# A change to a kernel

A Trainium2 kernel in Tile for eight cores. Each change is traced through the code before it is run; then its result is given, and at the end why.

## The inputs

From the reference program:

~~~python
D_MODEL = 1024
BATCH = 1
SEQ = 256
DEPTH = 1
N_MIXERS = 2
ATT_HEADS = 8
ATT_HEAD_DIM = D_MODEL // ATT_HEADS
MOBA_BLOCK = 256
MOBA_TOPK = 3
MOBA_QUERY_CHUNK = 32
MLSTM_HEADS = 8
MLSTM_DV = D_MODEL // MLSTM_HEADS
MLSTM_DQK = MLSTM_DV // 2
MLSTM_CHUNK = 64
GATE_SOFTCAP = 15.0
D_FF = 4 * D_MODEL
RMS_EPS = 1e-6
N_ATTN_LAYERS = (DEPTH + N_MIXERS - 1) // N_MIXERS
N_MLSTM_LAYERS = DEPTH // N_MIXERS
kernel_name = "hybrid_moba_mlstm_sandwich_block"
_drawn_inputs = setup_float32
def setup_float32(seed: int = 0) -> dict:
    key = jax.random.key(0)
    ks = jax.random.split(key, 16)
    f32 = jnp.float32
    def dense(k, shape):
        return jax.random.normal(k, shape, f32) * shape[-2] ** -0.5
    def gain(k, shape):
        return 1.0 + 0.05 * jax.random.normal(k, shape, f32)
    H = MLSTM_HEADS
    mlstm_in = 2 * H * MLSTM_DQK + 2 * H * MLSTM_DV + 2 * H
    i_bias = 0.1 * jax.random.normal(ks[13], (N_MLSTM_LAYERS, H), f32)
    f_bias = 3.0 + 0.5 * jax.random.normal(ks[14], (N_MLSTM_LAYERS, H), f32)
    return {
        "x": jax.random.normal(ks[0], (BATCH, SEQ, D_MODEL), f32),
        "norm_mix_pre": gain(ks[1], (DEPTH, D_MODEL)),
        "norm_mix_post": gain(ks[2], (DEPTH, D_MODEL)),
        "norm_ffn_pre": gain(ks[3], (DEPTH, D_MODEL)),
        "norm_ffn_post": gain(ks[4], (DEPTH, D_MODEL)),
        "w_up": dense(ks[5], (DEPTH, D_MODEL, D_FF)),
        "w_down": dense(ks[6], (DEPTH, D_FF, D_MODEL)),
        "attn_w_qkv": dense(ks[7], (N_ATTN_LAYERS, D_MODEL, 3 * ATT_HEADS * ATT_HEAD_DIM)),
        "attn_w_o": dense(ks[8], (N_ATTN_LAYERS, ATT_HEADS * ATT_HEAD_DIM, D_MODEL)),
        "mlstm_w_in": dense(ks[9], (N_MLSTM_LAYERS, D_MODEL, mlstm_in)),
        "mlstm_b_gates": jnp.concatenate([i_bias, f_bias], axis=-1),
        "mlstm_norm_h": gain(ks[10], (N_MLSTM_LAYERS, H * MLSTM_DV)),
        "mlstm_w_out": dense(ks[11], (N_MLSTM_LAYERS, H * MLSTM_DV, D_MODEL)),
    }
def setup_float32(seed=0):
    import zlib
    import numpy as np
    out = dict(_drawn_inputs(seed))
    spreads = {}
    factors = {}
    for name, (base, spread) in spreads.items():
        noise = np.random.default_rng([zlib.crc32(name.encode()), seed]).standard_normal(out[name].shape)
        drawn = base * np.exp(spread * noise) if base else spread * noise
        out[name] = __import__('jax').numpy.asarray(drawn.astype(out[name].dtype))
    for name, factor in factors.items():
        out[name] = (out[name] * factor).astype(out[name].dtype)
    return out
def setup_inputs():
    return {k: jnp.asarray(v).astype(jnp.bfloat16) for k, v in setup_float32(0).items()}
~~~

## The kernel

This version passes the check below.

~~~python
import ml_dtypes
import numpy as np
from concourse import bass, mybir
from concourse.kernels.custom_comms.operand import DstId, remote_transfer
from concourse.libnrt import PhysicalAddress
from concourse.replica_groups import get_dma_mask_from_physical, logical_to_physical_core_id
BF16 = mybir.dt.bfloat16
F32 = mybir.dt.float32
I32 = mybir.dt.int32
ALU = mybir.AluOpType
ACT = mybir.ActivationFunctionType
AX = mybir.AxisListType
ENG = mybir.EngineType
EPS = 1e-6
NEG = -1e30
GROUPS = [list(range(8))]
OUT = 10
def input_shard_spec():
    every = ("core_a", "core_b", "hbm")
    return {
        "w_up": (None, None, every),
        "w_down": (None, every, None),
        "attn_w_o": (None, every, None),
    }
def share(mask, c, n):
    engines = [e for e in range(16) if mask >> e & 1]
    return sum(1 << e for e in engines[c::n])
def kernel(tc, ins, outs):
    nc = tc.nc
    x, out = ins["x"][0], outs[0][0]
    wqkv, wo = ins["attn_w_qkv"][0], ins["attn_w_o"][0]
    wup, wdown = ins["w_up"][0], ins["w_down"][0]
    slopes = nc.inline_tensor(
        np.exp2(-np.arange(1, 9)).astype(ml_dtypes.bfloat16).reshape(8, 1), name="slopes"
    )
    with (
        tc.sbuf_pool(name="sb", bufs=1) as sb,
        tc.psum_pool(name="psa", bufs=4) as psa,
        tc.psum_pool(name="psb", bufs=3) as psb,
        tc.psum_pool(name="psw", bufs=1) as psw,
    ):
        u_all = [[sb.tile([128, 512], BF16, name=f"u_all{t}{d}") for d in range(2)] for t in range(2)]
        hT_all = [[sb.tile([128, 8, 16 * n], BF16, name=f"hT_all{t}{n}") for n in (2, 6)] for t in range(2)]
        y_all = [[sb.tile([128, n], BF16, name=f"y_all{t}{i}") for i, n in enumerate(ns)]
                 for t, ns in enumerate(((512, 512), (512, 256, 128, 128)))]
        out_all = [sb.tile([128, n, 512], BF16, name=f"out_all{i}") for i, n in enumerate((2, 1, 1))]
        warm = sb.tile([128, 512], BF16, name="warm")
        nc.vector.memset(warm[:], 0.0)
        with (
            tc.collective(
                replica_groups=GROUPS,
                sems=OUT + 3,
                shared_outs=[t[:] for t in (*u_all[0], *u_all[1], *hT_all[0], *hT_all[1], *y_all[0], *y_all[1], *out_all)],
            ) as cc,
            tc.manual_schedule(engines={ENG.PE, ENG.Activation, ENG.DVE, ENG.SP}),
        ):
            x_sb = [sb.tile([128, 2, 512], BF16, name=f"x_sb{i}") for i in range(2)]
            xr = x.rearrange("(tt p) d -> p tt d", p=128)
            wq_sb = [sb.tile([128, 8, 128], BF16, name=f"wq{j}") for j in range(3)]
            wq_r = wqkv.rearrange("(h p k) (j c) -> p h k j c", h=2, k=4, j=3)
            g1 = sb.tile([128, 2, 4], BF16, name="g1")
            sl = sb.tile([128, 1], BF16, name="sl")
            nc.vector.memset(sl[:], 0.0)
            xo = [sb.tile([128, 128], BF16, name=f"xo{t}") for t in range(2)]
            wo_sb = sb.tile([128, 1024], BF16, name="wo_sb")
            wup_sb = [sb.tile([128, n, 512], BF16, name=f"wup{n}") for n in (6, 2)]
            wdn_sb = [sb.tile([128, 4, n], BF16, name=f"wdn{i}") for i, n in enumerate((256, 256, 512))]
            gains = [sb.tile([128, 128], BF16, name=n) for n in ("gpost", "gfpre")]
            gpost, gfpre = gains
            nc.sync.dma_start(out=x_sb[0][:], in_=xr[:, :, :512])
            nc.scalar.dma_start(out=g1[:], in_=ins["norm_mix_pre"][0].rearrange("(h p k) -> p h k", h=2, k=4))
            nc.scalar.dma_start(out=x_sb[1][:], in_=xr[:, :, 512:])
            nc.scalar.preload_act_table_set("natural_log_exp_and_others")
            pid = nc.sync.partition_id()
            for j in range(3):
                for hf in range(2):
                    ks = slice(4 * hf, 4 * hf + 4)
                    nc.sync.dma_start(out=wq_sb[j][:, ks], in_=wq_r[:, hf, :, j, bass.ds(pid * 128, 128)])
                    if (j, hf) == (1, 0):
                        nc.sync.dma_start(out=sl[0:1, :], in_=slopes[bass.ds(pid, 1), :])
            nc.sync.dma_start(out=wo_sb[:], in_=wo)
            wup_r = wup.rearrange("(k q) f -> q k f", q=128)
            for k in range(0, 4, 2):
                nc.sync.dma_start(out=wup_sb[0][:, k:k + 2], in_=wup_r[:, k:k + 2])
            xo_r = x.rearrange("(u t) (e j) -> u e t j", u=2, e=8)
            for tt in range(2):
                nc.sync.dma_start(out=xo[tt][:], in_=xo_r[tt, :, bass.ds(pid * 16, 16), :])
            def load_gain(dst, name):
                nc.sync.dma_start(
                    out=dst[:],
                    in_=ins[name][0:1, :].rearrange("o (e j) -> e o j", e=8).broadcast_to([8, 16, 128]))
            load_gain(gpost, "norm_mix_post")
            load_gain(gfpre, "norm_ffn_pre")
            wdn_r = wdown.rearrange("(p c) d -> p c d", c=4)
            wps = psw.tile([128, 512], F32, name="wps")
            def fill(n, cols=256):
                for _ in range(n):
                    nc.tensor.matmul(wps[:, :cols], warm[:, :128], warm[:, :cols], start=True, stop=True)
            dif = sb.tile([128, 128], F32, name="dif")
            nc.gpsimd.iota(dif[:], pattern=[[1, 128]], base=0, channel_multiplier=-1,
                           allow_small_or_imprecise_dtypes=True)
            ident = sb.tile([128, 128], BF16, name="ident")
            nc.vector.tensor_single_scalar(ident[:], dif[:], 0.0, ALU.is_equal)
            identf = sb.tile([128, 128], F32, name="identf")
            nc.vector.tensor_single_scalar(identf[:], dif[:], 0.0, ALU.is_equal)
            ones = sb.tile([128, 128], BF16, name="ones")
            nc.vector.memset(ones[:], 1.0)
            epsb = sb.tile([128, 1], F32, name="epsb")
            nc.vector.memset(epsb[:], EPS)
            dsc = sb.tile([128, 2, 256], F32, name="dsc")
            dist = sb.tile([128, 2, 256], BF16, name="dist")
            for tt in range(2):
                n = 128 * (tt + 1)
                nc.gpsimd.iota(dsc[:, tt, :n], pattern=[[1, n]], base=-128 * tt, channel_multiplier=-1,
                               allow_small_or_imprecise_dtypes=True)
                nc.gpsimd.affine_select(out=dist[:, tt, :n], in_=dsc[:, tt, :n], compare_op=ALU.is_ge, fill=NEG,
                                        base=128 * tt, pattern=[[-1, n]], channel_multiplier=1)
            dscT = sb.tile([128, 128], F32, name="dscT")
            distT = sb.tile([128, 2, 128], BF16, name="distT")
            nc.gpsimd.iota(dscT[:], pattern=[[-1, 128]], base=0, channel_multiplier=1,
                           allow_small_or_imprecise_dtypes=True)
            nc.gpsimd.affine_select(out=distT[:, 1], in_=dscT[:], compare_op=ALU.is_ge, fill=NEG,
                                    base=0, pattern=[[1, 128]], channel_multiplier=-1)
            nc.gpsimd.iota(distT[:, 0], pattern=[[-1, 128]], base=-128, channel_multiplier=1,
                           allow_small_or_imprecise_dtypes=True)
            dii = sb.tile([128, 128], I32, name="dii")
            nc.gpsimd.iota(dii[:], pattern=[[1, 128]], base=0, channel_multiplier=-1)
            dii2 = sb.tile([128, 64, 2], I32, name="dii2")
            nc.gpsimd.iota(dii2[:], pattern=[[2, 64], [0, 2]], base=1, channel_multiplier=-1)
            bsum2 = sb.tile([128, 64, 2], F32, name="bsum2")
            dm31 = sb.tile([128, 64, 2], I32, name="dm31")
            bsump = sb.tile([128, 128], BF16, name="bsump")
            sel2 = sb.tile([128, 2, 16, 2], BF16, name="sel2")
            bsum = sb.tile([128, 128], F32, name="bsum")
            bsumb = sb.tile([128, 128], BF16, name="bsumb")
            dm15 = sb.tile([128, 128], I32, name="dm15")
            sel = sb.tile([128, 2, 32], BF16, name="sel")
            epsl = sb.tile([128, 1], F32, name="epsl")
            nc.vector.memset(epsl[:], EPS * 2.0 ** 40)
            dmask = sb.tile([128, 128], F32, name="dmask")
            nc.vector.tensor_scalar(dmask[:], identf[:], 31.5, -32.0, ALU.mult, ALU.add)
            F32R = mybir.dt.float32r
            def token_sum(dst, groups, rows):
                nc.tensor.matmul(dst, groups.bitcast(F32R), rows.bitcast(F32R), start=True, stop=True)
            def rsqrt_mean(dst, src, scratch, bias):
                nc.scalar.activation(scratch, src, ACT.Ln, bias=bias, scale=1.0 / 1024)
                nc.scalar.activation(dst, scratch, ACT.Exp, scale=-0.5)
            fill(5, 512)
            ss = sb.tile([128, 4], F32, name="ss")
            junk = sb.tile([128, 2, 1024], BF16, name="junk")
            g1f = sb.tile([128, 8], F32, name="g1f")
            xTp = [sb.tile([128, 2, 256], BF16, name=f"xT{k}") for k in range(4)]
            xT = [xTp[k // 2][:, k % 2] for k in range(8)]
            xview = [t[:].rearrange("p t (q k) -> p t k q", k=4) for t in x_sb]
            pts = [psa.tile([128, 2, 256], F32, name="pt", tag="a") for _ in range(4)]
            pt7 = psb.tile([128, 256], F32, name="pt7", tag="b")
            def transpose(ks):
                for k in ks:
                    for tt in range(2):
                        dst = pt7[:] if k == 7 else pts[k // 2][:, k % 2]
                        nc.tensor.matmul(dst[:, tt * 128:(tt + 1) * 128], xview[k // 4][:, tt, k % 4], ident[:],
                                         start=True, stop=True)
            def stat_act(tt, hf):
                nc.scalar.activation(junk[:, tt, 512 * hf:512 * hf + 512], x_sb[hf][:, tt],
                                     ACT.Square, scale=1.0 / 32, accum_out=ss[:, 2 * tt:2 * tt + 1])
            def stat_dve(tt, hf):
                nc.vector.tensor_tensor_reduce(
                    junk[:, tt, 512 * hf:512 * hf + 512], x_sb[hf][:, tt],
                    x_sb[hf][:, tt], 1.0, 1024 * EPS, ALU.mult, ALU.add,
                    accum_out=ss[:, 2 * tt + 1:2 * tt + 2])
            def evac_act(k):
                nc.scalar.activation(xT[k], pts[k // 2][:, k % 2], ACT.Copy, scale=g1f[:, k:k + 1])
            def evac_dve(k):
                nc.vector.tensor_tensor(xTp[k // 2][:], pts[k // 2][:],
                                        g1[:, k // 4, k % 4:k % 4 + 2].unsqueeze(2).broadcast_to([128, 2, 256]), ALU.mult)
            transpose(range(4))
            transpose(range(4, 8))
            stat_act(1, 0)
            stat_dve(0, 0)
            nc.gpsimd.tensor_copy(g1f[:], g1[:].rearrange("p h k -> p (h k)"))
            evac_dve(0)
            stat_act(0, 1)
            evac_act(2)
            evac_act(3)
            stat_dve(1, 1)
            evac_dve(4)
            rstd = sb.tile([128, 4], F32, name="rstd")
            sident = sb.tile([128, 128], BF16, name="sident")
            for tt in range(2):
                nc.scalar.activation(rstd[:, 2 + tt:3 + tt], ss[:, 2 * tt + 1:2 * tt + 2], ACT.Ln,
                                     bias=ss[:, 2 * tt:2 * tt + 1], scale=1.0 / 1024)
            rstb = sb.tile([128, 2, 2], BF16, name="rstb")
            nc.scalar.activation(rstd[:, 0:2], rstd[:, 2:4], ACT.Exp, scale=-0.5)
            nc.scalar.activation(rstb[:, 0], rstd[:, 2:4], ACT.Exp, scale=-0.5)
            evac_act(6)
            nc.vector.tensor_scalar(xT[7], pt7[:], g1f[:, 7:8], None, ALU.mult)
            nc.vector.tensor_tensor(rstb[:, 1], rstd[:, 0:2], rstb[:, 0], ALU.subtract)
            nc.vector.tensor_single_scalar(dm15[:], dii[:], 15, ALU.bitwise_and)
            nc.vector.memset(sel[:], 0.0)
            nc.vector.tensor_single_scalar(bsum[:], dm15[:], 0, ALU.is_equal)
            qps = psb.tile([128, 256], F32, name="qps", tag="b")
            kps = [psb.tile([128, 128], F32, name=f"kps{t}", tag="b") for t in range(2)]
            rps = wps[:, :256]
            sc1 = psa.tile([128, 256], F32, name="sc1", tag="a")
            sc0 = psa.tile([128, 128], F32, name="sc0", tag="a")
            st1 = psa.tile([128, 2, 128], F32, name="st1", tag="a")
            st0 = psa.tile([128, 128], F32, name="st0", tag="a")
            def query(ks):
                for k in ks:
                    nc.tensor.matmul(qps[:], wq_sb[0][:, k], xT[k], start=k == 0, stop=k == 6)
            query((0, 1, 2, 3))
            query((4, 5))
            def key(hf, tt):
                for k in range(4 * hf, 4 * hf + 4):
                    nc.tensor.matmul(kps[tt][:], wq_sb[1][:, k], xT[k][:, tt * 128:(tt + 1) * 128],
                                     start=k == 0, stop=k == 7)
            key(0, 0)
            slps = psb.tile([128, 1], F32, name="slps", tag="b")
            nc.tensor.matmul(slps[:], ones[:], sl[:], start=True, stop=True)
            nc.vector.tensor_scalar(sident[:], ident[:], slps[:], None, ALU.mult)
            for tt in range(2):
                for hl in range(2):
                    nc.tensor.matmul(rps[:, tt * 128:(tt + 1) * 128],
                                     rstb[:, hl, tt:tt + 1].broadcast_to([128, 128]),
                                     ident[:], start=hl == 0, stop=hl == 1)
            query((7, 6))
            key(0, 1)
            key(1, 0)
            key(1, 1)
            nc.tensor.matmul(sc0[:], sident[:], dist[:, 0, :128], start=True, stop=False)
            nc.tensor.matmul(st0[:], sident[:], distT[:, 1], start=True, stop=False)
            rB = sb.tile([128, 256], F32, name="rB")
            nc.scalar.copy(rB[:], rps)
            qT = sb.tile([128, 256], BF16, name="qT")
            kT = sb.tile([128, 256], BF16, name="kT")
            v = sb.tile([128, 2, 128], BF16, name="v")
            nc.vector.scalar_tensor_tensor(qT[:], qps[:], 128.0 ** -0.5, rB[:], ALU.mult, ALU.mult)
            for tt in range(2):
                ts = slice(128 * tt, 128 * tt + 128)
                nc.vector.tensor_tensor(kT[:, ts], kps[tt][:], rB[:, ts], ALU.mult)
            vps = [psb.tile([128, 128], F32, name=f"vps{t}", tag="b") for t in range(2)]
            def value(tt, ks):
                for k in ks:
                    nc.tensor.matmul(vps[tt][:], xT[k][:, tt * 128:(tt + 1) * 128], wq_sb[2][:, k],
                                     start=k == 0, stop=k == 7)
            value(0, range(4))
            nc.tensor.matmul(sc0[:], qT[:, :128], kT[:, :128], start=False, stop=True)
            nc.tensor.matmul(st0[:], kT[:, :128], qT[:, :128], start=False, stop=False)
            nc.tensor.matmul(sc1[:], sident[:], dist[:, 1], start=True, stop=False)
            nc.tensor.matmul(st1[:], sident[:], distT[:], start=True, stop=False)
            nc.tensor.matmul(sc1[:], qT[:, 128:], kT[:], start=False, stop=True)
            value(0, range(4, 8))
            pT = wup_sb[1][:].rearrange("p k (a b) -> p (k a) b", b=128)
            nmax = sb.tile([128, 2], BF16, name="nmax")
            for tt, sc in ((0, sc0), (1, sc1)):
                if tt == 1:
                    nc.vector.tensor_copy(bsumb[:], bsum[:])
                    for j in range(2):
                        nc.vector.tensor_single_scalar(
                            sel[:, j, 16 * j:16 * j + 16], dm15[:, 16 * j:16 * j + 16], 0, ALU.is_equal)
                    nc.vector.tensor_scalar(v[:, 0], vps[0][:], rstd[:, 0:1], None, ALU.mult)
                nc.vector.tensor_reduce(nmax[:, tt:tt + 1], sc[:], AX.X, ALU.max, negate=True)
            nm = [nmax[:, tt:tt + 1].broadcast_to([128, 128]) for tt in range(2)]
            nc.tensor.matmul(st0[:], nm[0], ident[:], start=False, stop=True)
            value(1, range(8))
            nc.scalar.activation(pT[:, 0], st0[:], ACT.Exp)
            nc.vector.tensor_scalar(v[:, 1], vps[1][:], rstd[:, 1:2], None, ALU.mult)
            rl = sb.tile([128, 2], F32, name="rl")
            oT = sb.tile([128, 256], BF16, name="oT")
            uo = [[sb.tile([128, 512], BF16, name=f"uo{t}{d}") for d in range(2)] for t in range(2)]
            lps = psb.tile([128, 2], F32, name="lps", tag="b")
            def scale_dve(dst, src, tt):
                nc.vector.tensor_scalar(dst, src, rl[:, tt:tt + 1], None, ALU.mult)
            def scale_act(dst, src, tt):
                nc.scalar.activation(dst, src, ACT.Copy, scale=rl[:, tt:tt + 1])
            def attend(tt):
                ops = psb.tile([128, 128], F32, name=f"ops{tt}", tag="b")
                for sc in range(tt + 1):
                    nc.tensor.matmul(ops[:], v[:, sc], pT[:, tt + sc], start=sc == 0, stop=sc == tt)
                for sc in range(tt + 1):
                    nc.tensor.matmul(lps[:, tt:tt + 1], pT[:, tt + sc], ones[:, 0:1],
                                     start=sc == 0, stop=sc == tt)
                nc.scalar.copy(oT[:, tt * 128:(tt + 1) * 128], ops[:])
                if tt == 0:
                    nc.vector.reciprocal(rl[:, 0:1], lps[:, 0:1])
            def project_out(tt, dd):
                for i, (lo, hi) in enumerate(((0, 288), (288, 512)) if tt == 0 else ((0, 512),)):
                    pool, tag = (psb, "b") if (tt, dd, i) == (0, 1, 1) else (psa, "a")
                    yps = pool.tile([128, hi - lo], F32, name="yps", tag=tag)
                    nc.tensor.matmul(yps[:], oT[:, tt * 128:(tt + 1) * 128], wo_sb[:, dd * 512 + lo:dd * 512 + hi],
                                     start=True, stop=True)
                    scale = (scale_act, scale_dve)[i if tt == 0 else dd]
                    scale(uo[tt][dd][:, lo:hi], yps[:], tt)
                sem = cc.sems[2 if tt else dd]
                inc = cc.remote_dma_broadcast_einops(
                    u_all[tt][dd][:], uo[tt][dd][:], remote_sem=sem,
                    rearrange="R (S p) d -> S (R p) d")
                if tt == 0:
                    cc.wait_inc(sem, inc, acquire=[u_all[0][dd][:]])
                elif dd == 1:
                    cc.wait_inc(sem, 2 * inc, acquire=[t[:] for t in u_all[1]])
            attend(0)
            nc.tensor.matmul(st1[:, 0], kT[:, :128], qT[:, 128:], start=False, stop=False)
            nc.tensor.matmul(st1[:, 1], kT[:, 128:], qT[:, 128:], start=False, stop=False)
            nc.tensor.matmul(st1[:, 0], nm[1], ident[:], start=False, stop=False)
            nc.tensor.matmul(st1[:, 1], nm[1], ident[:], start=False, stop=True)
            nc.scalar.activation(pT[:, 1:3], st1[:], ACT.Exp)
            project_out(0, 0)
            project_out(0, 1)
            attend(1)
            nc.sync.dma_start(out=wup_sb[1][:], in_=wup_r[:, 6:])
            nc.vector.reciprocal(rl[:, 1:2], lps[:, 1:2])
            for dd in range(2):
                project_out(1, dd)
            gpf = sb.tile([128, 128], BF16, name="gpf")
            nc.vector.scalar_tensor_tensor(gpf[:], gpost[:], 2.0 ** 20, gfpre[:], ALU.mult, ALU.mult)
            fill(1)
            nc.scalar.copy(wup_sb[0][0:1, 4, 0:1], uo[1][0][0:1, 0:1])
            nc.sync.dma_start(out=wup_sb[0][:, 4:6], in_=wup_r[:, 4:6])
            tp = [psb.tile([128, 128], F32, name=f"tp{t}", tag="b") for t in range(2)]
            tot = psb.tile([128, 2], F32, name="tot", tag="b")
            st = sb.tile([128, 4], F32, name="st")
            jk = sb.tile([128, 128], BF16, name="jk")
            rr = sb.tile([128, 2, 2], F32, name="rr")
            ups, ug, d1 = {}, {}, {}
            hT = [sb.tile([128, 128], BF16, name=f"hT{t}") for t in range(2)]
            def rank_sum(name, parts):
                total = psa.tile([128, 128], F32, name=name, tag="a")
                for g in range(4):
                    for j in range(2):
                        col = 128 * (2 * (g % 2) + j)
                        nc.tensor.matmul(total[32 * g:32 * g + 32], sel[:, j], parts[g // 2][:, col:col + 128],
                                         start=j == 0, stop=j == 1)
                return total
            def rank_sum2(name, parts):
                total = psa.tile([128, 128], F32, name=name, tag="a")
                for j in range(2):
                    for g in range(4):
                        part, col = parts[j], 128 * g
                        if j == 1 and len(parts) == 4 and g >= 2:
                            part, col = parts[g], 0
                        nc.tensor.matmul(total[32 * g:32 * g + 32], sel2[:, j].rearrange("k p j -> k (p j)"),
                                         part[:, col:col + 128], start=j == 0, stop=j == 1)
                return total
            def project(tt):
                nc.scalar.activation(jk[:], ups[tt][:], ACT.Square, accum_out=st[:, tt:tt + 1])
                ug[tt] = sb.tile([128, 128], BF16, name=f"ug{tt}")
                nc.vector.tensor_tensor(ug[tt][:], ups[tt][:], gpf[:], ALU.mult)
            def rms(tt):
                token_sum(tot[:, tt:tt + 1], bsum[:], st[:, tt:tt + 1])
                nc.scalar.activation(rr[:, tt, 1:2], tot[:, tt:tt + 1], ACT.Ln, bias=epsl[:], scale=2.0 ** 30)
                d1[tt] = sb.tile([128, 128], BF16, name=f"d1{tt}")
                nc.scalar.activation(d1[tt][:], dmask[:], ACT.Exp, scale=rr[:, tt, 1:2])
            def gather(tt):
                nc.tensor.matmul(tp[tt][:], ug[tt][:], d1[tt][:], start=False, stop=True)
                for w in range(2):
                    cols = slice(0, 32) if w == 0 else slice(32, 128)
                    copy = nc.vector.tensor_copy if tt == 0 else nc.scalar.copy
                    copy(hT[tt][:, cols], tp[tt][:, cols])
                    sem = cc.sems[3 + 2 * tt + w]
                    inc = cc.remote_dma_broadcast_einops(
                        hT_all[tt][w][:], hT[tt][:, cols], remote_sem=sem, repeat="R p f -> S p R f")
                    cc.wait_inc(sem, inc, acquire=[hT_all[tt][w][:]])
            h = [sb.tile([128, 128], F32, name=f"h{t}") for t in range(2)]
            e3 = sb.tile([128, 2, 2], F32, name="e3")
            def residual(tt):
                nc.scalar.activation(rr[:, tt, 0:1], rr[:, tt, 1:2], ACT.Exp, scale=-0.5)
                ug2 = sb.tile([128, 128], F32, name=f"ugp{tt}")
                nc.vector.scalar_tensor_tensor(ug2[:], ups[tt][:], 2.0 ** 20, gpost[:], ALU.mult, ALU.mult)
                nc.vector.scalar_tensor_tensor(h[tt][:], ug2[:], rr[:, tt, 0:1], xo[tt][:], ALU.mult, ALU.add)
            ups[0] = rank_sum("ups0", u_all[0])
            project(0)
            xg = [sb.tile([128, 128], BF16, name=f"xg{t}") for t in range(2)]
            for tt in range(2):
                nc.vector.tensor_tensor(xg[tt][:], xo[tt][:], gfpre[:], ALU.mult)
            fill(3)
            rms(0)
            fill(3)
            nc.vector.tensor_copy(wdn_sb[0][0:1, 0, 0:1], d1[0][0:1, 0:1])
            nc.sync.dma_start(out=wdn_sb[0][:], in_=wdn_r[:, :, :256])
            for tt in range(2):
                nc.tensor.matmul(tp[tt][:], xg[tt][:], ident[:], start=True, stop=False)
            gather(0)
            ups[1] = rank_sum("ups1", u_all[1])
            project(1)
            nc.vector.tensor_single_scalar(dm31[:], dii2[:], 31, ALU.bitwise_and)
            nc.vector.tensor_single_scalar(bsum2[:], dm31[:], 2, ALU.is_lt)
            nc.vector.tensor_copy(bsump[:].rearrange("k (g p j) -> k g p j", g=4, j=2),
                                  bsumb[:].rearrange("k (j g p) -> k g p j", g=4, j=2))
            nc.vector.memset(sel2[:], 0.0)
            for j in range(2):
                nc.vector.tensor_copy(sel2[:, j, :, j], sel[:, 0, :16])
            fill(2)
            rms(1)
            residual(0)
            fill(4)
            st2 = sb.tile([128, 2, 2], BF16, name="st2")
            hp = [sb.tile([128, 128], F32, name=f"hp{t}") for t in range(2)]
            gfp = sb.tile([128, 128], BF16, name="gfp")
            def next_half():
                gather(1)
                residual(1)
                nc.scalar.copy(wdn_sb[1][0:1, 0, 0:1], hT[1][0:1, 64:65])
                nc.sync.dma_start(out=wdn_sb[1][:], in_=wdn_r[:, :, 256:512])
                for c in range(0, 512, 256):
                    nc.sync.dma_start(out=wdn_sb[2][:, :, c:c + 256], in_=wdn_r[:, :, 512 + c:768 + c])
                gf_v = ins["norm_ffn_post"][0:1, :].rearrange("o (j g c) -> j g o c", j=2, g=4)
                for j in range(2):
                    nc.sync.dma_start(out=gfp[j::2], in_=gf_v[j].broadcast_to([4, 16, 128]))
                for j in range(2):
                    for tt in range(2):
                        nc.sync.dma_start(out=hp[tt][j::2], in_=h[tt][64 * j:64 * j + 64])
            y = [[sb.tile([128, 512], BF16, name=f"y{t}{d}") for d in range(2)] for t in range(2)]
            wv = [t[:].rearrange("p k (q c) -> p k c q", c=4) for t in wup_sb]
            aT = [sb.tile([128, 4, 128], BF16, name=f"aT{t}") for t in range(2)]
            for tt in range(2):
                aps = [(psb if c < 2 + tt else psa).tile([128, 128], F32, name="aps", tag="b" if c < 2 + tt else "a")
                       for c in range(4)]
                for w in range(2):
                    for c in range(4):
                        if (tt, w, c) == (0, 0, 3):
                            next_half()
                        for e in (range(2), range(2, 8))[w]:
                            i = 16 * (e - 2 * w)
                            nc.tensor.matmul(aps[c][:], wv[e // 6][:, e % 6, c], hT_all[tt][w][:, :, i:i + 16],
                                             start=e == 0, stop=e == 7)
                for c in range(4):
                    r = sb.tile([128, 128], F32, name=f"r{tt}{c}")
                    nc.scalar.activation(r[:], aps[c][:], ACT.Relu)
                    nc.vector.tensor_tensor(aT[tt][:, c], r[:], r[:], ALU.mult)
                if tt == 0:
                    for u in range(2):
                        nc.scalar.activation(jk[:], h[u][:], ACT.Square, accum_out=st[:, 2 + u:3 + u])
                    nc.vector.tensor_copy(st2[:, 0], st[:, 2:4])
                    nc.vector.tensor_tensor(st2[:, 1], st[:, 2:4], st2[:, 0], ALU.subtract)
            toth = psa.tile([128, 2], F32, name="toth", tag="a")
            for hl in range(2):
                nc.tensor.matmul(toth[:], bsump[:], st2[:, hl], start=hl == 0, stop=hl == 1)
            nc.vector.tensor_scalar(e3[:, 0], toth[:], 1.0 / 1024, EPS, ALU.mult, ALU.add)
            nc.vector.scalar_tensor_tensor(e3[:, 1], e3[:, 0], EPS, e3[:, 0], ALU.mult, ALU.mult)
            for tt in range(2):
                for dd in range(2):
                    banks = [(0, 256), (256, 512)]
                    if (tt, dd) == (1, 1):
                        banks = [(0, 256), (256, 384), (384, 512)]
                    for lo, hi in banks:
                        yps = psa.tile([128, hi - lo], F32, name="yps", tag="a")
                        col = dd * 512 + lo
                        wd, col = (wdn_sb[col // 256], col % 256) if col < 512 else (wdn_sb[2], col - 512)
                        for c in range(4):
                            nc.tensor.matmul(yps[:], aT[tt][:, c], wd[:, c, col:col + hi - lo],
                                             start=c == 0, stop=c == 3)
                        if lo == 0 or hi == 384:
                            nc.vector.tensor_copy(y[tt][dd][:, lo:hi], yps[:])
                        else:
                            nc.scalar.copy(y[tt][dd][:, lo:hi], yps[:])
                    pieces = banks if (tt, dd) == (1, 1) else ((0, 512),)
                    for i, (lo, hi) in enumerate(pieces):
                        k = dd + i
                        sem = cc.sems[7 + tt + k // 2]
                        inc = cc.remote_dma_broadcast_einops(
                            y_all[tt][k][:], y[tt][dd][:, lo:hi], remote_sem=sem,
                            rearrange="R (S p) d -> S (R p) d")
                        if k % 2:
                            cc.wait_inc(sem, inc * 2, acquire=[t[:] for t in y_all[tt][k - 1:k + 1]])
            s3 = sb.tile([128, 2, 4], F32, name="s3")
            o = [sb.tile([128, 128], BF16, name=f"o{t}") for t in range(2)]
            zps, zg = {}, {}
            def total(tt):
                if tt == 0:
                    zps[0] = rank_sum2("zps", y_all[0])
                else:
                    zps[1] = rank_sum2("zps", y_all[1])
            def square(tt):
                nc.scalar.activation(jk[:], zps[tt][:], ACT.Square, accum_out=s3[:, tt, 0:1])
                zg[tt] = sb.tile([128, 128], F32, name=f"zg{tt}")
                nc.vector.tensor_tensor(zg[tt][:], zps[tt][:], gfp[:], ALU.mult)
            def mean(tt):
                tot3 = psb.tile([128, 1], F32, name="tot3", tag="b")
                token_sum(tot3[:], bsum2[:].rearrange("k a b -> k (a b)"), s3[:, tt, 0:1])
                nc.scalar.activation(s3[:, tt, 3:4], tot3[:], ACT.Ln, bias=e3[:, 1, tt:tt + 1], scale=1.0 / 1024)
            def norm(tt):
                nc.scalar.activation(s3[:, tt, 2:3], s3[:, tt, 3:4], ACT.Exp, scale=-0.5)
                nc.vector.scalar_tensor_tensor(o[tt][:], zg[tt][:], s3[:, tt, 2:3], hp[tt][:], ALU.mult, ALU.add)
            total(0)
            square(0)
            mean(0)
            norm(0)
            total(1)
            square(1)
            mean(1)
            norm(1)
            for t, cols in ((y[1][0], (0,)), (y[1][1], (0, 256, 384))):
                for c in cols:
                    nc.gpsimd.memset(t[0:1, c:c + 1], 0.0)
            for arm in tc.SwitchCoreId([ENG.Pool], n=128):
                first = arm.logical - arm.logical % 8
                phys = [logical_to_physical_core_id(first + r, node_id_4=0, trn_type="TRN2") for r in range(8)]
                root = PhysicalAddress.from_phys(phys[0])
                masks = [get_dma_mask_from_physical(q, phys[0]) for q in phys]
                r = arm.logical % 8
                for tt in range(2):
                    buf, g = (0, r // 4) if tt == 0 else (1 + r // 4, 0)
                    row = 32 * (r % 4)
                    cc.remote_dma_fused([
                        remote_transfer(
                            dst_ids=[DstId(rid=root.rid, pnc=root.pnc)],
                            dma_engine_mask=share(masks[r], i, 4),
                            remote_sem=cc.sems[OUT + buf].sem,
                            src=o[tt][32 * i:32 * i + 32],
                            dst=out_all[buf][row:row + 32, g, 128 * i:128 * i + 128])
                        for i in range(4)])
                if r == 0:
                    for buf, ms in enumerate((masks, masks[:4], masks[4:])):
                        cc.wait_inc(cc.sems[OUT + buf], sum(m.bit_count() for m in ms), acquire=[out_all[buf][:]])
            with tc.If(pid == 0):
                halves = out.rearrange("(u g q) (h c) -> u (q h) g c", u=2, g=2, h=2)
                nc.sync.dma_start(out=halves[0], in_=out_all[0][:])
                for g in range(2):
                    nc.sync.dma_start(out=halves[1][:, g:g + 1], in_=out_all[1 + g][:])
~~~

## The check

Each version is built for the chip and then run in the instruction-level simulator with its race detector on. The run must end, and the outputs must be finite and agree with the reference within bounds. A version can fail by a data race, a semaphore race, a deadlock, NaN or inf, wrong values, a read of memory that it has not written, or a refusal by the build. The simulator fills memory that was never written with NaN and refuses most reads of bytes that still belong to an earlier tile. Tile gives a tile its slot at its first write; tiles of one tag take their slots in the order in which the code first writes them, while other ready work may be reordered; a deadlock over slots is found when the kernel is built. The race detector takes semaphore waits and drains, with what follows from them, as order. Queue order serves between TensorE's matmuls and transposes, except in the row-tile case below; on another engine it does not order a compute instruction's write after an earlier compute instruction's read, whatever the distance. It also counts as data races, when nothing orders them, two engines on one PSUM bank and 32-partition quadrant, reads included; two matmuls from different row tiles of one tiling mode into one bank and quadrant; and two Pool instructions in which different Q7 cores both read or both write the same 16 partitions, the cores being counted from each operand's start partition. A wait on an engine's compute instruction covers its earlier compute instructions. Most reads of SBUF or PSUM bytes last written under another tensor's name are refused, padding included.

## Change 1, to the kernel above

~~~diff
--- before.py
+++ after.py
@@ -76,7 +76,7 @@
                 for hf in range(2):
                     ks = slice(4 * hf, 4 * hf + 4)
                     nc.sync.dma_start(out=wq_sb[j][:, ks], in_=wq_r[:, hf, :, j, bass.ds(pid * 128, 128)])
-                    if (j, hf) == (1, 0):
+                    if (j, hf) == (1, 1):
                         nc.sync.dma_start(out=sl[0:1, :], in_=slopes[bass.ds(pid, 1), :])
             nc.sync.dma_start(out=wo_sb[:], in_=wo)
             wup_r = wup.rearrange("(k q) f -> q k f", q=128)
@@ -215,9 +215,6 @@
                     nc.tensor.matmul(kps[tt][:], wq_sb[1][:, k], xT[k][:, tt * 128:(tt + 1) * 128],
                                      start=k == 0, stop=k == 7)
             key(0, 0)
-            slps = psb.tile([128, 1], F32, name="slps", tag="b")
-            nc.tensor.matmul(slps[:], ones[:], sl[:], start=True, stop=True)
-            nc.vector.tensor_scalar(sident[:], ident[:], slps[:], None, ALU.mult)
             for tt in range(2):
                 for hl in range(2):
                     nc.tensor.matmul(rps[:, tt * 128:(tt + 1) * 128],
@@ -225,6 +222,8 @@
                                      ident[:], start=hl == 0, stop=hl == 1)
             query((7, 6))
             key(0, 1)
+            slps = st0[:, 0:1]
+            nc.tensor.matmul(slps, ones[:], sl[:], start=True, stop=True)
             key(1, 0)
             key(1, 1)
             nc.tensor.matmul(sc0[:], sident[:], dist[:, 0, :128], start=True, stop=False)
@@ -234,6 +233,7 @@
             qT = sb.tile([128, 256], BF16, name="qT")
             kT = sb.tile([128, 256], BF16, name="kT")
             v = sb.tile([128, 2, 128], BF16, name="v")
+            nc.vector.tensor_scalar(sident[:], ident[:], slps, None, ALU.mult)
             nc.vector.scalar_tensor_tensor(qT[:], qps[:], 128.0 ** -0.5, rB[:], ALU.mult, ALU.mult)
             for tt in range(2):
                 ts = slice(128 * tt, 128 * tt + 128)
~~~

### Trace

1. The diff, in order.
 - Hunk 1: the DMA of one slope into `sl[0:1, :]` moves on the SP queue from after `wq_sb[1]` half 0 to after half 1.
 - Hunk 2: the `slps` tile (pool psb, tag "b"), its matmul and the DVE write of `sident` leave their place after `key(0, 0)`.
 - Hunk 3: `slps` becomes the view `st0[:, 0:1]` (pool psa, tag "a"), and its matmul goes between `key(0, 1)` and `key(1, 0)`.
 - Hunk 4: the DVE write `sident = ident * slps` goes after the tile declarations of `qT`, `kT`, `v`, just before the `qT` product.

2. Hunk 1. Does `sl` still arrive before its use? Writers are `nc.vector.memset(sl[:], 0.0)` over 128 partitions and then the DMA to partition 0. The only reader is the slope matmul, traced after both. Tile tracks both overlaps and generates the semaphores. The condition `(1, 1)` is met exactly once in the loops (j=1, hf=1). This closes as a matter of timing only.

3. Hunk 2, tag "b", three slots. First writes are now `pt7`, `qps`, `kps0`, `kps1`, then `vps0`, `vps1`. `kps1` needs a slot, and `pt7` gives one after `nc.vector.tensor_scalar(xT[7], pt7[:], ...)`. That DVE line depends only on the transposes, `g1f` and earlier DVE work, and it stands before `key(1, 0)`. `vps0` needs `qps` or a later release, which the `qT` product gives, and that product is traced before `value(0, range(4))`. No cycle appears here.

4. Hunk 3, tag "a", four slots, all held at first by `pts`. First writes are now `st0` (by the slope matmul), `sc0`, `sc1`, `st1`. All four `pts` are evacuated into `xT`, which `query((7, 6))` and the earlier queries already need before the slope matmul on PE. So slots free up. Operands: `ones` [128,128] stationary, `sl` [128,1] moving, output [128,1] fp32 in one bank. This is legal, and a [P,1] pointer scalar from PSUM is an accepted DVE operand.

5. Hunk 4: who writes `sident`, and who reads it first? Its only write in the printed code is `nc.vector.tensor_scalar(sident[:], ident[:], slps, None, ALU.mult)`. The code order around it after the change is:
 - `key(1, 0)`, `key(1, 1)`
 - `nc.tensor.matmul(sc0[:], sident[:], dist[:, 0, :128], start=True, stop=False)`
 - `nc.tensor.matmul(st0[:], sident[:], distT[:, 1], start=True, stop=False)`
 - `nc.scalar.copy(rB[:], rps)`
 - the `tensor_scalar` that writes `sident`
 - the `qT` product.

 Both context matmuls of hunk 4 stand above the write. The tile declaration `sident = sb.tile([128, 128], BF16, ...)` has no memset.

6. Could a dependency still bring the write ahead of those reads? Dependencies follow from access history in traced order. A read traced before a write gives a write-after-read edge: the DVE write waits for the two matmuls, not the reverse. PE and DVE are also listed in `tc.manual_schedule(engines={ENG.PE, ENG.Activation, ENG.DVE, ENG.SP})`. Nothing makes the matmul wait for the multiply, so the `sc0` matmul takes as its stationary operand 128x128 bf16 that no instruction has written. The tile has not even been given a slot, because that comes at its first write.

7. A second fault lies behind it. The slope sits in column 0 of `st0`. The `st0` matmul with `start=True` writes all 128 columns of that tile; the Trainium skill's PSUM page says a `first_mm` matmul clears the bits of its bank and overwrites. So column 0 no longer holds the slope when the DVE multiply reads it. It would hold column 0 of `sident.T @ distT[:, 1]`. The multiply would then form `sident` from that for the `sc1` and `st1` bias matmuls.

8. Collision check on the same bank: the DVE read of `st0[:, 0:1]` comes after the `st0` bias matmul and before `st0`'s next matmul with `kT`, `qT`. The tile tracker orders both sides, so no race is added. The remaining `sident` readers, `sc1` and `st1`, are traced after the write and are ordered by it.

9. Forecast. The certain fault, on every schedule and met first, is the read of `sident` by the `sc0` matmul before any write of those bytes. The overwritten slope in `st0` comes later. Were the read allowed, NaN would pass into the scores, but the read itself of unwritten memory is the earlier event. Expected failure: a read of memory never written.

Verdict before the run: it reads memory that it has not written, or goes out of bounds (chance of passing: 2 in 100).

### Result

The version read memory that it had not written, or went out of bounds.

~~~text
concourse.bass_interp.WorkerFailure: Worker process crashed during simulation: 1 (exit code 1), 2 (exit code 1), 3 (exit code 1), 4 (exit code 1), 5 (exit code 1), 6 (exit code 1), 7 (exit code 1), 8 (exit code 1)
Worker 1 raised RuntimeError: Attempt to read data for sbuf tensor sident_255 (id: 70) accessed memory that's uninitialized
(The other workers' errors are in this exception's `raised`, and on stderr.)
~~~

## Trying a fix

Steps 5 and 6 found it: `sident_255` in the message is the stationary operand of the `sc0` bias matmul, traced above its only write. The write must precede both bias matmuls; placed before `st0`'s, it also saves the slope that step 7 sees overwritten.

~~~diff
--- before.py
+++ after.py
@@ -227,4 +227,5 @@
             key(1, 0)
             key(1, 1)
+            nc.vector.tensor_scalar(sident[:], ident[:], slps, None, ALU.mult)
             nc.tensor.matmul(sc0[:], sident[:], dist[:, 0, :128], start=True, stop=False)
             nc.tensor.matmul(st0[:], sident[:], distT[:, 1], start=True, stop=False)
@@ -234,5 +235,4 @@
             kT = sb.tile([128, 256], BF16, name="kT")
             v = sb.tile([128, 2, 128], BF16, name="v")
-            nc.vector.tensor_scalar(sident[:], ident[:], slps, None, ALU.mult)
             nc.vector.scalar_tensor_tensor(qT[:], qps[:], 128.0 ** -0.5, rB[:], ALU.mult, ALU.mult)
             for tt in range(2):
~~~

All four bias matmuls now wait for the multiply, and the multiply waits only for the slope matmul, which stands earlier on TensorE, so no cycle arises. The `st0` bias matmul overwrites column 0 only after the slope is read. `kps1` takes the slot of `pt7`, and four tag "a" tiles follow four evacuated `pts`. DVE order is unchanged. The remaining risk is a fault elsewhere that the first one hid, which looks small. Chance of passing: 92 in 100.

The patched version was refused by the build.

~~~text
[INTERNAL_ERROR] [NCC_INLA001] Unhandled exception with message: === BIR verification failed ===
Reason: Instruction output is consumed by FP32r matmult I-432 but is not rounded to FP32r
Instruction: I-422
Opcode: Activation
Instruction Source: (Activation: I-422)Source Kernel "test_kernel:timed_kernel"File "kernel.py",line 346
~~~

### A second try, on top of the first

The `sident` read no longer shows, but no simulator result follows: the build refuses, so another fault shows. I-422, an Activation at line 346, is the Square in `project` whose `accum_out` writes `st` as F32. I-432 is likely the matmul of `rms(0)`: `token_sum` relabels `bsum` and `st` with `bitcast(F32R)`, which rounds nothing, while the verifier wants a producer that rounds. Neither change 1 nor the first patch touches these lines, and the kernel above passed with them; why the refusal appears only now is not shown. A repair can supply rounded producers or consume the sums as the F32 they are. The second needs one place and also covers `mean`, where `bsum2` and `s3` take the same unrounded path.

~~~diff
--- before.py
+++ after.py
@@ -140,7 +140,6 @@
             dmask = sb.tile([128, 128], F32, name="dmask")
             nc.vector.tensor_scalar(dmask[:], identf[:], 31.5, -32.0, ALU.mult, ALU.add)
-            F32R = mybir.dt.float32r
             def token_sum(dst, groups, rows):
-                nc.tensor.matmul(dst, groups.bitcast(F32R), rows.bitcast(F32R), start=True, stop=True)
+                nc.tensor.matmul(dst, groups, rows, start=True, stop=True)
             def rsqrt_mean(dst, src, scratch, bias):
                 nc.scalar.activation(scratch, src, ACT.Ln, bias=bias, scale=1.0 / 1024)
~~~

With both operands F32, no FP32r matmul remains in the kernel, so the rule in the message has nothing to apply to. Writers, readers, tiles and their order stay the same, and F32 sums are at least as exact. The open risk is that the refusal came from something that the moved slope changed and the message does not name, in which case another refusal would follow; the `sident` order also awaits its first simulator run. Chance of passing: 80 in 100.

The patched version passed the check.

The pass confirms that the moved `sident` write serves both bias matmuls, and that the build takes the F32 sums; the patched version was not run on a chip. It cures the order fault and keeps change 1's slope column and later DMA. It gives up FP32r operands in `token_sum`. That I-432 belongs to `rms(0)` stays a guess, and why only the first patched version was refused is unexplained. The message does not name the `sc0` matmul as reader; that was inferred.

## Why change 1 failed

Dependencies follow traced accesses, so a read traced first gets no wait on a later write, and the check refuses most reads of memory never written, this matmul's among them. The order comes from the code. Before the change the multiply stood right after the slope matmul, ahead of both readers.

The first try's build stated a second rule: an output that an FP32r matmul consumes has to be rounded to FP32r. The `bitcast` in `token_sum` does no rounding. The kernel before the change passed with it, and change 1 reached the simulator with it, so the runs do not show what made the rule strike there, nor that change 1 brought it about. The pass shows only that the refusal is gone once both operands are F32.

A chip would be harmed by the late write too (not run): the `sc0` and `st0` biases would be formed from stale SBUF bytes, since nothing in the code orders the write first.

The trace in hindsight. Step 5 decided it, by listing the traced order, and step 6 closed the escape through dependencies. Step 5 misplaces the two bias matmuls as context of hunk 4: the `sc0` matmul is the last context line of hunk 3, and the `st0` matmul is in no hunk. Both do stand above the write, so its finding holds. Step 3 measures the release of `pt7` against `key(1, 0)`, while `kps1` is first written in `key(0, 1)`; the `xT[7]` line stands above that call too, so its conclusion holds.

The second fault of step 7, column 0 of `st0` overwritten before the multiply reads it, was not reached by the run. The patched version still keeps the slope in `st0[:, 0:1]`, but reads it before the `start=True` bias matmul, so it does not have that fault. Its pass also settles that the check accepts this shared use of the `st0` bank.

No step looks at the operands of `token_sum`, which change 1 leaves alone. The two tries differ only in `token_sum`, so their runs show that F32 operands ended the refusal of the first; they do not show that the order fault needed them.

To carry over. When a change moves the write of a tile or lends a PSUM tile to a temporary, list every reader in traced order and check that the write stands above the first one, and that the temporary is read before the tile's own `start=True` matmul.
